# A change to a kernel

A Trainium2 kernel in raw Bass for eight cores. Each change is traced through the code before it is run; then its result is given, and at the end why.

## The reference

~~~python
import jax, jax.numpy as jnp
from jax import lax
import numpy as np
D_MODEL = 1024
BATCH = 8
SEQ = 2048
DEPTH = 1
DEC_BATCH = 128
DEC_SEQ = 1
PAST_LEN = 16384
PAGE_SIZE = 128
N_META = 16
POOL_WINDOWS = (2, 4, 8, 16)
N_POOL_GROUPS = len(POOL_WINDOWS)
POOL_WIDTH = D_MODEL // 2
POOL_GC = POOL_WIDTH // N_POOL_GROUPS
POOL_OUT_GC = D_MODEL // N_POOL_GROUPS
POOL_BUF = max(POOL_WINDOWS) - 1
CONV_WIDTH = D_MODEL // 2
CONV_W = 3
D_FF = 2816
EPS = 1e-6
IN_SIZES = (POOL_WIDTH, CONV_WIDTH, CONV_WIDTH, CONV_WIDTH, D_MODEL, D_MODEL)
IN_SPLITS = tuple(int(s) for s in np.cumsum(IN_SIZES)[:-1])
IN_TOTAL = int(sum(IN_SIZES))
kernel_name = "pool_shortconv_gated_hybrid_step"
def rmsnorm(x, g):
    xf = x.astype(jnp.float32)
    y = xf * lax.rsqrt(jnp.mean(xf * xf, axis=-1, keepdims=True) + EPS)
    return (y * g.astype(jnp.float32)).astype(x.dtype)
def causal_dwconv(x, buf, w):
    T = x.shape[1]
    xp = jnp.concatenate([buf.astype(x.dtype), x], axis=1)
    y = xp[:, 0:T] * w[0]
    for k in range(1, CONV_W):
        y = y + xp[:, k:k + T] * w[k]
    return y, xp[:, T:]
def multiscale_pool(u, buf, pos0, w_pool, scale):
    B, T, _ = u.shape
    up = jnp.concatenate([buf.astype(u.dtype), u], axis=1)
    cs = jnp.cumsum(up.astype(jnp.float32), axis=1)
    cs = jnp.pad(cs, ((0, 0), (1, 0), (0, 0)))
    hi = cs[:, POOL_BUF + 1:POOL_BUF + 1 + T]
    pos = (pos0 + jnp.arange(T)).astype(jnp.int32)
    uf = u.astype(jnp.float32)
    outs = []
    for g, w in enumerate(POOL_WINDOWS):
        sl = slice(g * POOL_GC, (g + 1) * POOL_GC)
        lo = cs[:, POOL_BUF + 1 - w:POOL_BUF + 1 - w + T, sl]
        cnt = jnp.minimum(w, pos + 1).astype(jnp.float32)[None, :, None]
        outs.append((hi[..., sl] - lo) / cnt - uf[..., sl])
    pooled = jnp.stack(outs, axis=2).astype(u.dtype)
    mixed = jnp.einsum('btgc,gco->btgo', pooled, w_pool).reshape(B, T, D_MODEL)
    return mixed * scale, up[:, T:]
def trunk_layer(x, pos0, buf_pool, buf_conv, buf_ffn, w_in, w_pool, pool_scale, w_conv,
                w_conv_out, w_o, w_up, w_ffn_conv, w_down, g_pre_mix, g_post_mix,
                g_pre_ffn, g_post_ffn):
    h = rmsnorm(x, g_pre_mix)
    z = h @ w_in
    u, v, bg, cg, ga, gb = jnp.split(z, IN_SPLITS, axis=-1)
    a, new_pool = multiscale_pool(u, buf_pool, pos0, w_pool, pool_scale)
    cv, new_conv = causal_dwconv(cg * v, buf_conv, w_conv)
    b = (bg * cv) @ w_conv_out
    merged = jax.nn.sigmoid(ga) * a + jax.nn.sigmoid(gb) * b
    x = x + rmsnorm(merged @ w_o, g_post_mix)
    h = rmsnorm(x, g_pre_ffn)
    upc, new_ffn = causal_dwconv(h @ w_up, buf_ffn, w_ffn_conv)
    gate, val = jnp.split(upc, 2, axis=-1)
    y = (jax.nn.silu(gate) * val) @ w_down
    x = x + rmsnorm(y, g_post_ffn)
    return x, new_pool, new_conv, new_ffn
def setup_inputs(seed: int = 0) -> dict:
    key = jax.random.key(seed)
    ks = jax.random.split(key, 20)
    f32 = jnp.float32
    nrm = lambda k, shape, s: jax.random.normal(k, shape, f32) * s
    return {
        "x_prompt": nrm(ks[0], (BATCH, SEQ, D_MODEL), 1.0),
        "x_sample": nrm(ks[1], (DEC_BATCH, DEC_SEQ, D_MODEL), 1.0),
        "state_pool": nrm(ks[2], (DEPTH, DEC_BATCH, POOL_BUF, POOL_WIDTH), 1.0),
        "state_conv": nrm(ks[3], (DEPTH, DEC_BATCH, CONV_W - 1, CONV_WIDTH), 1.0),
        "state_ffn": nrm(ks[4], (DEPTH, DEC_BATCH, CONV_W - 1, 2 * D_FF), 1.0),
        "meta_tokens": nrm(ks[5], (N_META, D_MODEL), 1.0),
        "w_in": nrm(ks[6], (DEPTH, D_MODEL, IN_TOTAL), D_MODEL ** -0.5),
        "w_pool": nrm(ks[7], (DEPTH, N_POOL_GROUPS, POOL_GC, POOL_OUT_GC), POOL_GC ** -0.5),
        "pool_scale": 1.0 + nrm(ks[8], (DEPTH, D_MODEL), 0.05),
        "w_conv": nrm(ks[9], (DEPTH, CONV_W, CONV_WIDTH), CONV_W ** -0.5),
        "w_conv_out": nrm(ks[10], (DEPTH, CONV_WIDTH, D_MODEL), CONV_WIDTH ** -0.5),
        "w_o": nrm(ks[11], (DEPTH, D_MODEL, D_MODEL), D_MODEL ** -0.5),
        "w_up": nrm(ks[12], (DEPTH, D_MODEL, 2 * D_FF), D_MODEL ** -0.5),
        "w_ffn_conv": nrm(ks[13], (DEPTH, CONV_W, 2 * D_FF), CONV_W ** -0.5),
        "w_down": nrm(ks[14], (DEPTH, D_FF, D_MODEL), D_FF ** -0.5),
        "g_pre_mix": 1.0 + nrm(ks[15], (DEPTH, D_MODEL), 0.05),
        "g_post_mix": 1.0 + nrm(ks[16], (DEPTH, D_MODEL), 0.05),
        "g_pre_ffn": 1.0 + nrm(ks[17], (DEPTH, D_MODEL), 0.05),
        "g_post_ffn": 1.0 + nrm(ks[18], (DEPTH, D_MODEL), 0.05),
    }
def reference(x_prompt, x_sample, state_pool, state_conv, state_ffn, meta_tokens, w_in, w_pool,
              pool_scale, w_conv, w_conv_out, w_o, w_up, w_ffn_conv, w_down, g_pre_mix,
              g_post_mix, g_pre_ffn, g_post_ffn):
    meta = jnp.broadcast_to(meta_tokens.astype(x_prompt.dtype)[None], (BATCH, N_META, D_MODEL))
    xp = jnp.concatenate([meta, x_prompt], axis=1)
    xs = x_sample
    zp_pool = jnp.zeros((BATCH, POOL_BUF, POOL_WIDTH), xp.dtype)
    zp_conv = jnp.zeros((BATCH, CONV_W - 1, CONV_WIDTH), xp.dtype)
    zp_ffn = jnp.zeros((BATCH, CONV_W - 1, 2 * D_FF), xp.dtype)
    pp, pc, pf, sp, sc, sf = [], [], [], [], [], []
    for l in range(DEPTH):
        params = (w_in[l], w_pool[l], pool_scale[l], w_conv[l], w_conv_out[l], w_o[l], w_up[l],
                  w_ffn_conv[l], w_down[l], g_pre_mix[l], g_post_mix[l], g_pre_ffn[l],
                  g_post_ffn[l])
        xp, np_, nc_, nf_ = trunk_layer(xp, 0, zp_pool, zp_conv, zp_ffn, *params)
        pp.append(np_); pc.append(nc_); pf.append(nf_)
        xs, ns_p, ns_c, ns_f = trunk_layer(xs, PAST_LEN, state_pool[l], state_conv[l],
                                           state_ffn[l], *params)
        sp.append(ns_p); sc.append(ns_c); sf.append(ns_f)
    y_prompt = xp[:, N_META:]
    y_sample = xs
    return (y_prompt, y_sample, jnp.stack(pp), jnp.stack(pc), jnp.stack(pf),
            jnp.stack(sp), jnp.stack(sc), jnp.stack(sf))
~~~

## The kernel

This version passes the check below. Parts that the changes do not touch are left out, as marked.

~~~python
import numpy as np
import concourse.bass as bass
import concourse.mybir as mybir
from concourse.bass_utils import run_bass_kernel_spmd
F32 = mybir.dt.float32
BF16 = mybir.dt.bfloat16
AF = mybir.ActivationFunctionType
ALU = mybir.AluOpType
AX = mybir.AxisListType
NCORES = 8
NS = 16
D = 1024
KC = 8
DFF = 2816
FC = 22
EPS = 1e-6
WINS = (2, 4, 8, 16)
NTOK = 2080
TA = (512, 392, 392, 392, 392)
OA = (0, 512, 904, 1296, 1688)
NTA = 5
NMX = 512
NA = 392
SCA = NA - NS
TB_N = (448, 464, 448, 448, 256)
OB = (0, 448, 912, 1360, 1808)
NTB = 5
NB = 464
FH = FC // 2
HW = FH * 128
JORD = [j for i in range(FH) for j in (i, FH + i)]
NBL = TB_N[-1]
# ... lines 33 to 39 stand in the diff
C_WF = 52
C_IC = 184
C_EPS = 248
FSEQ = (("v", 0), ("c", 0), ("v", 1), ("c", 1), ("u", 0), ("v", 2), ("c", 2), ("b", 0),
        ("b", 1), ("v", 3), ("c", 3), ("b", 2), ("u", 1), ("b", 3), ("u", 2), ("u", 3))
NRAW = (7, 7)
M0, M1 = 9, 12
# ... lines 47 to 51 left out
class _Op:
    __slots__ = ("idx", "eng", "fn", "dma", "deps", "sig", "sem", "val", "dur", "byts", "pri",
                 "start", "end", "succ", "nd", "tab", "flt", "off")
class Sched:
# ... lines 56 to 60 left out
    def add(self, eng, fn, r=(), w=(), dma=False, dur=0.0, byts=0, pri=0, tab=None, after=(), flt=False):
# ... lines 62 to 64 left out
        op.pri, op.off = 0.0, pri
        op.sig, op.sem, op.val, op.tab, op.flt = False, None, 0, tab, flt
        raw, oth = set(), set()
        lw, rd = self.last_w, self.readers
        rt, wt = self._tok(r), self._tok(w)
        for t in rt:
            if t in lw:
                raw.add(lw[t])
# ... lines 73 to 83 left out
        deps = set(raw)
# ... lines 85 to 239 left out
    def emit(self, eng, e):
        known = {}
        ops = self.ops
        for op in self.seqs[eng]:
            need = {}
            for d in op.deps:
                dop = ops[d]
                k = id(dop.sem)
                if k not in need or need[k][1] < dop.val:
                    need[k] = (dop.sem, dop.val, dop.end)
# ... lines 250 to 259 left out
def build_nc():
    from contextlib import ExitStack
    nc = bass.Bass("TRN2", target_bir_lowering=False)
    def din(name, shape):
        return nc.dram_tensor(name, list(shape), F32, kind="ExternalInput").ap()
    def dout(name, shape):
        return nc.dram_tensor(name, list(shape), F32, kind="ExternalOutput").ap()
# ... lines 267 to 279 left out
    y_last = dout("y_last", [NBL, D])
# ... lines 281 to 286 left out
    w_dns = nc.dram_tensor("w_dns", [5, 4, 128, HW], BF16).ap()
    xtok = nc.dram_tensor("xtok", [NBL, D], F32).ap()
# ... lines 289 to 291 left out
    big = stack.enter_context(nc.sbuf_tensor("big", [128, SBW], F32))
    ps = stack.enter_context(nc.psum_tensor("ps", [128, 4096], F32))
    class Buf:
        def __init__(self, off, n, width, bf16=False):
            self.off, self.n, self.width, self.bf16 = off, n, width, bf16
            self.cw = width // 2 if bf16 else width
            assert off % GR == 0 and self.cw % GR == 0, (off, self.cw)
            self.words = n * self.cw
            self.end = off + self.words
            assert self.end <= SBW, self.end
            flat = big[:, off:off + self.words]
            if bf16:
                flat = flat.bitcast(BF16)
            self.flat = flat
            self.ap = flat.rearrange("p (c n) -> p c n", c=n)
        def t(self, c0=0, n=None):
            n = self.n - c0 if n is None else n
            return ("sb", self.off + c0 * self.cw, n * self.cw)
    class Alloc:
        def __init__(self, lo):
            self.o = lo
        def __call__(self, n, width, bf16=False):
            b = Buf(self.o, n, width, bf16)
# ... lines 315 to 317 left out
    CSTB = com(1, 256)
# ... lines 319 to 322 left out
    SD = com(3, NMX)
# ... lines 324 to 330 left out
    def per_tile(n, bf16, offs):
        return [Buf(o, n, TA[t], bf16) for t, o in enumerate(offs)]
    al = Alloc(A0)
    o_merged = al(KC, NMX, True).off
    o_gt = al(4, NMX).off
    o_h1 = al(KC, NA, True).off
    POOLB = al(4, NMX, True)
    BGCVB = al(4, NMX, True)
    o_h0 = al(KC, NMX, True).off
    o_h2s = al(KC, NA, True).off
    UW, PW = NMX + 16, NMX + 8
    U = al(4, UW)
    P = al(4, PW)
    o_cv = al(2, NMX).off
    o_pt = al(2, UW).off
    F_END = al.o
    o_x = al(KC, NMX).off
    o_r = o_cv + 5 * NA + 32 + KC * NA
# ... lines 349 to 357 stand in the diff
    H2S = [XSQ2[0]] + per_tile(KC, True, [o_h2s] * NTA)[1:4] + [XSQ2[4]]
    MERGED = per_tile(KC, True, [o_merged] * NTA)
    RAW = [MERGED[0], Buf(o_gt, KC, NA, True)]
    PS = [(1, 0), (1, 2)] + [(0, None)] * 3
    H = per_tile(KC, True, [o_h1 if t % 2 else o_h0 for t in range(NTA)])
    GT = per_tile(4, False, [o_gt] * NTA)
    POOLED = per_tile(4, True, [POOLB.off, o_h2s] + [POOLB.off] * 3)
    BGCV = per_tile(4, True, [BGCVB.off, POOLED[1].end] + [BGCVB.off] * 3)
    CV = [Buf(o_cv, 2, NMX), Buf(o_r, 3, NA)] + [Buf(o_cv, 3, NA)] * 3
    PT = [Buf(o_pt, 2, UW), Buf(CV[1].end, 2, NA + 16)] + [Buf(CV[2].end, 2, NA + 16)] * 3
    assert PT[2].end <= X[2].off and BGCV[1].end <= U.off and PT[1].end <= R[0].end
    ST_POOL = Buf(o_h2s, 4, 15 * NS)
    class Blocks:
        def __init__(self, offs):
            self.b = [Buf(o, 1, KC * 128, True) for o in offs]
        def ap(self, i):
            return self.b[i].ap[:, 0, :]
        def t(self, i):
            return self.b[i].t()
    BW = KC * 64
    NMID = 12
    NR, NW = 3, 4
    W_UP = Blocks([W0 + BW * i for i in range(16)] + [U.off + BW * i for i in range(NMID)] +
                  [W0 + BW * (16 + i) for i in range(16)])
    assert U.off + BW * NMID <= F_END
    DW = FC * 64
    ring = Alloc(W_POOL.off)
    W_DN = [ring(1, FC * 128, True) for _ in range(4)]
    WQ = {(4, 1): Buf(W0, 4, HW, True), (0, 0): Buf(W0 + 2 * DW, 4, HW, True),
          (4, 0): Buf(W0 + 16 * BW + 1024, 4, HW, True), (0, 1): Buf(W_DN[2].off, 4, HW, True)}
# ... lines 388 to 390 left out
    bl = Alloc(GT[4].end)
    h2a = bl(KC, TB_N[0] + 8, True)
    assert Y.end <= h2a.off and h2a.end <= POOLB.off
    STG = Buf(bl.o, 1, 200)
    assert STG.end <= POOLB.off
    TB.append(bl(2, NB))
    g0 = bl(FC, TB_N[0], True)
    assert h2a.off >= GT[4].end and g0.end <= U.off, (h2a.off, g0.end)
    bl = Alloc(U.off + BW * NMID)
    g1 = bl(FC, NB, True)
# ... lines 401 to 408 stand in the diff
    assert SB5.end <= W_DN[3].end
    bl = Alloc(XSQ2[4].end)
    h2b = bl(KC, NB + 8, True)
    PRE = Buf(h2b.off + 800, 44, NS)
    PREW = Buf(ST_CONV.off - 44 * NS, 44, NS)
    H2, G = [h2a, h2b], [g0, g1]
    ST_FFN = Buf(h2b.off, 44, 2 * NS)
    assert ST_FFN.end <= PREW.off and PRE.end <= h2b.end <= ST_CONV.off
    TAIL = Buf(h2b.off, 1, 44 * 18)
    assert XSQ2[0].end <= ST_CONV.off
    bl = Alloc(U.off)
    X3 = [Buf(W0 + 4 * DW, 4, TB_N[3]), bl(4, TB_N[3])]
    assert X3[0].end <= W0 + 16 * BW
    G4B = bl(1, D)
    XTOK = [bl(1, D), Buf(W0 + 16 * BW, 1, D)]
    YTOK = [bl(1, D), bl(1, D)]
    JUNK = bl(1, 512, True)
    assert bl.o <= U.off + BW * NMID
    ROWS = (0, 4, 1, 5, 2, 6, 3, 7)
    VSUM = {4: ((1, 0), (1, 1), ALU.add), 3: ((0, 0), (0, 1), ALU.add), 2: ((0, 0), (1, 1), ALU.add),
            1: ((0, 1), (1, 1), ALU.subtract), 0: ((0, 0), (1, 0), ALU.subtract)}
    def wdn_load(s):
        m, buf = ROWS[s], W_DN[s % NW]
        wload(buf, w_dn[m:m + 1], 0, after=[last_pe[0]])
    def wdn_store(s):
        m, buf = ROWS[s], W_DN[s % NW]
        sp_dma(w_dnb[m], buf.flat, [buf.t()], [("wdb", m)], 128 * FC * 128 * 2, after=[last_pe[0]])
    st_rr = [0]
    def wsum(m):
        bufs = [W_DN[(2 * m + i) % NW] for i in range(2)]
        for v, ((r0, h0), (r1, h1), op) in VSUM.items():
            for c, (lo, n) in enumerate(((0, HW),) if m < 2 else ((0, 768), (768, HW - 768))):
                o = WST[m // 2][st_rr[0] % len(WST[m // 2])]
                st_rr[0] += 1
                i0, i1 = (bufs[r].flat[:, h * HW + lo:h * HW + lo + n] for r, h in ((r0, h0), (r1, h1)))
                dve(lambda e, o=o, i0=i0, i1=i1, op=op, n=n: e.tensor_tensor(out=o.flat[:, 0:n], in0=i0, in1=i1, op=op),
                    [x.t() for x in (bufs[r0], bufs[r1])], [o.t()], n, rate=2.0, after=[last_pe[0]])
                sp_dma(w_dns[v, m, :, lo:lo + n], o.flat[:, 0:n], [o.t()], [("wds", v, m, c)], 128 * n * 2)
    STEPS = [(p, md) for p in "FGABCDE" for md in range(2)]
    WSRC = {"A": 2, "B": 1, "E": 0, "F": 4, "G": 3}
    QSRC = {"C": (4, 1), "D": (0, 0)}
    RING = [(t, p, md) for t in range(1, NTB - 1) for p, md in STEPS if t < NTB - 2 or p in WSRC]
# ... lines 451 to 459 left out
    def sw_load(s):
        if s >= len(RING):
            return
        _, p, md = RING[s]
        buf = W_DN[s % NR]
        src, dep = w_src(p, md)
        sp_dma(buf.flat.rearrange("p (m c) -> p m c", m=2), src, dep, [buf.t()], 128 * 2 * HW * 2, after=[last_pe[0]])
    def q_load(r0, o, md):
        buf = WQ[(r0, o)]
# ... lines 469 to 472 left out
    def bank(b, n, lo=0):
        return ps[:, b * 512 + lo:b * 512 + n]
    S = Sched()
    bank_rr = [0]
    SB = 7
# ... lines 478 to 481 left out
    KCST = CSTB.t()
    def act(fn, r, w, n, psum=False, ap=0, **k):
        return S.add("act", fn, r, w, dur=n / 1.2 + (170 if psum else 200) + 93 * ap, **k)
    def dve(fn, r, w, n, psum=False, stt=False, rate=1.0, **k):
        S.add("dve", fn, r, w, dur=n / (0.96 * rate) + 155 + (55 if stt else 0), **k)
    def pool_tt(fn, r, w, n, **k):
        S.add("pool", fn, r, w, dur=n * 2.17 + 100, **k)
    last_pe = [None]
# ... lines 490 to 498 left out
    def sp_dma(out, in_, r, w, byts, pri=0, after=()):
        return S.add("sp", lambda e: e.dma_start(out=out, in_=in_), r, w, dma=True, byts=byts, pri=pri, after=after)
    def pool_dma(out, in_, r, w, byts, acc=False, mx=4096, pri=0, after=()):
        if acc:
            return S.add("pool", lambda e: e.dma_start(out=out, in_=in_, accum_op=ALU.add, max_dma_last_dim=mx),
                         r, w, dma=True, byts=byts, pri=pri, after=after)
        return S.add("pool", lambda e: e.dma_start(out=out, in_=in_, max_dma_last_dim=mx), r, w, dma=True,
                     byts=byts, pri=pri, after=after)
    BL = KC * 128
    def wload(buf, src, m, after=()):
        rows, per = buf.n // src.shape[0], src.shape[2]
        return pool_dma(buf.flat[:, m * per:(m + 1) * per], src[m], [], [buf.t(m * rows, rows)], 128 * per * 4, mx=2048,
                        after=after)
    up_next = [0]
    def wup(n):
        i, hi = up_next[0], min(44, up_next[0] + n)
        up_next[0] = hi
        for k in range(i, hi):
            pool_dma(W_UP.ap(k), w_up[k], [], [W_UP.t(k)], 128 * BL * 4, mx=2048, after=[last_pe[0]])
    def load_x(t, parts, after=()):
        st, N = 4 // parts, TA[t]
        return [sp_dma(X[t].flat[:, q * st * 2 * N:(q + 1) * st * 2 * N].rearrange("p (c n) -> p c n", c=st),
                       xT[t][q * st:(q + 1) * st].rearrange("c p n -> p c n"),
                       [], [X[t].t(2 * q * st, 2 * st)], 128 * 2 * st * N * 4, after=after) for q in range(parts)]
    HSB = Buf(ST_CONV.off - 180, 1, 180)
    HS = HSB.ap[:, 0, 0:176].rearrange("p (j h c) -> p j h c", h=2, c=2)
    assert h2b.end <= HSB.off
# ... lines 526 to 529 left out
    def sums(sq, n, lo=0, flt=2500.0):
        pe([(bank(SB, n, lo), ONES, sq.ap[:, r, lo:n]) for r in range(2)], [ONESB.t(), sq.t(0, 2)], [("ps", SB)], n - lo, flt=flt)
    def ln_exp(i, n, sq=None, lo=0, ps_out=False, pri=0, after=()):
        s = SD.ap[:, i, lo:n]
        out, tok = (bank(SB, n, lo), ("ps", SB)) if ps_out else (s, SD.t(i, 1))
        act(lambda e: e.activation(out=s, in_=bank(SB, n, lo), func=AF.Ln, bias=cc(C_EPS)),
            [("ps", SB), "eps"], [SD.t(i, 1)], n, psum=True, ap=1, tab="ln", pri=pri, after=after)
        if sq is None:
            act(lambda e: e.activation(out=out, in_=s, func=AF.Exp, scale=-0.5), [SD.t(i, 1)], [tok], n, tab="ln", pri=pri)
            return
        s2 = SD.ap[:, sq, lo:n]
        act(lambda e: e.activation(out=s2, in_=s, func=AF.Exp, scale=-0.5), [SD.t(i, 1)], [SD.t(sq, 1)], n, tab="ln")
        act(lambda e: e.activation(out=s, in_=s, func=AF.Exp, scale=-1.0), [SD.t(i, 1)], [SD.t(i, 1)], n, tab="ln")
    def rstd(sq, i, sq2, n, lo=0, flt=2500.0):
        tree(sq, n)
        sums(sq, n, lo, flt=flt)
        ln_exp(i, n, lo=lo, sq=sq2)
    def prenorm_sq(t, q):
        sq = H[t]
        N = TA[t]
        act(lambda e: e.activation(out=sq.ap[:, 2 * q:2 * q + 2, 0:N], in_=X[t].ap[:, 2 * q:2 * q + 2, :], func=AF.Square),
            [X[t].t(2 * q, 2)], [sq.t(2 * q, 2)], 2 * N)
    def prenorm(t):
        for q in range(4):
            prenorm_sq(t, q)
        rstd(H[t], *(PS[t] if t > 1 else PS[t][::-1]), TA[t])
        for k in range(KC):
            prenorm_h(t, k)
    def prenorm_h(t, k):
        hb = H[t]
        dve(lambda e: e.scalar_tensor_tensor(out=hb.ap[:, k, :], in0=X[t].ap[:, k, :], scalar=cc(C_G1 + k),
                                             in1=SD.ap[:, PS[t][0], 0:TA[t]], op0=ALU.mult, op1=ALU.mult),
            [X[t].t(k, 1), SD.t(PS[t][0], 1), KCST], [hb.t(k, 1)], TA[t], stt=True)
    def lo_of(t, lo):
        return lo if t == 0 else 0
    def win_group(t, jj, b, lo, hb, k0=0, k1=KC):
        N = TA[t]
        wb = W_IN.ap[:, jj, :].rearrange("p (k c) -> p k c", k=KC)
        pe([(bank(b, N, lo), wb[:, k, :], hb.ap[:, k, lo:N]) for k in range(k0, k1)], [W_IN.t(jj, 1), hb.t(k0, k1 - k0)],
           [("ps", b)], N - lo, start=k0 == 0, stop=k1 == KC)
    cv_rr = [0] * NTA
    cv_of = {}
    def conv_c(t, c):
        last = t == NTA - 1
        N, lo = TA[t], lo_of(t, LO)
# ... lines 575 to 581 left out
        act(lambda e: e.activation(out=cv, in_=p[:, 2 + lo:2 + N], func=AF.Copy, scale=cc(C_WC + c)),
            [P.t(c, 1), KCST], [T], N, ap=1)
        for k in (1, 2):
            dve(lambda e, k=k: e.scalar_tensor_tensor(out=cv, in0=p[:, 2 + k + lo:2 + k + N], scalar=cc(C_WC + 4 * k + c),
                                                      in1=cv, op0=ALU.mult, op1=ALU.add),
                [P.t(c, 1), T, KCST], [T], N, stt=True)
        if last:
            cs = cb.ap[:, s, SCA:NA]
            sc = ST_CONV.ap[:, c, :].rearrange("p (r s) -> p r s", r=2)
            dve(lambda e: e.tensor_scalar(out=cs, in0=sc[:, 0, :], scalar1=cc(C_WC + c), scalar2=None, op0=ALU.mult),
                [ST_CONV.t(), KCST, T], [T], NS)
            dve(lambda e: e.scalar_tensor_tensor(out=cs, in0=sc[:, 1, :], scalar=cc(C_WC + 4 + c), in1=cs,
                                                 op0=ALU.mult, op1=ALU.add), [ST_CONV.t(), KCST, T], [T], NS)
            dve(lambda e: e.scalar_tensor_tensor(out=cs, in0=p[:, 4 + SCA:4 + NA], scalar=cc(C_WC + 8 + c), in1=cs,
                                                 op0=ALU.mult, op1=ALU.add), [P.t(c, 1), KCST, T], [T], NS)
        else:
            act(lambda e: e.activation(out=p[:, 2:4], in_=p[:, N + 2:N + 4], func=AF.Copy), [P.t(c, 1)], [P.t(c, 1)], 2)
    def pool_c(t, c):
        last = t == NTA - 1
        N, lo = TA[t], lo_of(t, LO)
# ... lines 602 to 617 left out
        dve(lambda e: e.scalar_tensor_tensor(out=po[:, lo:N], in0=cur[:, 16 + lo:W], scalar=1.0 / w, in1=u[:, 16 + lo:W],
                                             op0=ALU.mult, op1=ALU.subtract), [ct, U.t(c, 1)], [pd.t(c, 1)], N, stt=True)
        tm = RED.ap[:, c, :]
        if t == 0 and w > LO:
            dve(lambda e: e.tensor_tensor(out=tm[:, lo:16], in0=cur[:, 16 + lo:32],
                                          in1=CST[:, C_IC + 16 * c + lo:C_IC + 16 * c + 16],
                                          op=ALU.mult), [ct, KCST], [RED.t(c, 1)], NS)
            dve(lambda e: e.tensor_tensor(out=po[:, lo:16], in0=tm[:, lo:16], in1=u[:, 16 + lo:32], op=ALU.subtract),
                [RED.t(c, 1), U.t(c, 1), pd.t(c, 1)], [pd.t(c, 1)], NS)
        if last:
            dve(lambda e: e.tensor_tensor(out=tm, in0=tm, in1=u[:, 16 + SCA:W], op=ALU.add),
                [RED.t(c, 1), U.t(c, 1)], [RED.t(c, 1)], NS)
            dve(lambda e: e.scalar_tensor_tensor(out=po[:, SCA:NA], in0=tm, scalar=1.0 / w, in1=u[:, 16 + SCA:W],
                                                 op0=ALU.mult, op1=ALU.subtract),
# ... lines 632 to 634 left out
    def load_states():
        sp_dma(ST_POOL.flat.rearrange("p (c n) -> p c n", c=4), st_pool_d, [], [ST_POOL.t()], 128 * 960 * 4,
               after=[wo[7]])
        sp_dma(ST_CONV.flat, st_conv_d, [], [ST_CONV.t()], 128 * 128 * 4, after=[wo[7]])
        for c, w in enumerate(WINS):
# ... lines 640 to 643 left out
            else:
                dve(lambda e, c=c, w=w, sp_c=sp_c: e.tensor_reduce(
                    out=RED.ap[:, c, :], in_=sp_c[:, 16 - w:15, :].rearrange("p r s -> p s r"), axis=AX.X, op=ALU.add),
                    [ST_POOL.t(c, 1)], [RED.t(c, 1)], NS * w)
    cv_wait, cv_free = [[] for _ in range(NTA)], [x.n for x in CV]
    def conv_ready(t):
        while cv_wait[t] and cv_free[t]:
            cv_free[t] -= 1
            conv_c(t, cv_wait[t].pop(0))
    def F_lo(t, i):
        return lo_of(t, {"u": 0, "b": LO}.get(FSEQ[i][0], LOP))
    def F_block(t, i, b=None):
        kind, c = FSEQ[i]
        N, lo = TA[t], F_lo(t, i)
# ... lines 658 to 664 stand in the diff
            if raw:
                dve(lambda e: e.tensor_tensor(out=pv, in0=src, in1=SD.ap[:, PS[t][1], lo:N], op=ALU.mult),
                    [("ps", b), SD.t(PS[t][1], 1)], [P.t(c, 1)], N)
            else:
                act(lambda e: e.activation(out=pv, in_=src, func=AF.Copy), [("ps", b)], [P.t(c, 1)], N, psum=True)
        elif kind == "c":
            pv = P.ap[:, c, 4 + lo:4 + N]
            dve(lambda e: e.tensor_tensor(out=pv, in0=src, in1=pv, op=ALU.mult), [("ps", b), P.t(c, 1)], [P.t(c, 1)], N)
            cv_wait[t].append(c)
            conv_ready(t)
        elif kind == "u":
            u = U.ap[:, c, 16:16 + N]
            if raw:
                dve(lambda e: e.tensor_tensor(out=u, in0=src, in1=SD.ap[:, PS[t][0], 0:N], op=ALU.mult),
                    [("ps", b), SD.t(PS[t][0], 1)], [U.t(c, 1)], N)
# ... lines 680 to 682 left out
        else:
            bg, cb, s = BGCV[t], CV[t], cv_of[(t, c)]
            dve(lambda e: e.tensor_tensor(out=bg.ap[:, c, lo:N], in0=src, in1=cb.ap[:, s, lo:N], op=ALU.mult),
# ... lines 686 to 688 left out
    def small_states():
        sg = STG.ap[:, 0, :]
        for lo, n, src, buf in ((0, 15, U.ap[:, :, 16 + SCA - 15:16 + SCA], U), (60, 2, P.ap[:, :, 4 + SCA - 2:4 + SCA], P),
                                (68, NS, U.ap[:, :, 16 + SCA:16 + NA], U), (132, NS, P.ap[:, :, 4 + SCA:4 + NA], P)):
            S.add("pool", lambda e, lo=lo, n=n, src=src: e.tensor_copy(
                out=sg[:, lo:lo + 4 * n].rearrange("p (c n) -> p c n", c=4), in_=src), [buf.t()], [STG.t()], dur=250)
        sp_dma(o_small, sg[:, 0:196], [STG.t()], ["o1"], 128 * 196 * 4)
# ... lines 696 to 700 left out
    def gates(t, m):
        N, lo = TA[t], lo_of(t, LO)
        out = []
        for i in range(2):
            b, g = next_bank(), gt()
            win_group(t, 16 + 2 * m + i, b, lo, H[t])
            act(lambda e, b=b, g=g: e.activation(out=GT[t].ap[:, g, lo:N], in_=bank(b, N, lo), func=AF.Sigmoid),
# ... lines 708 to 710 left out
    def merge(t, m, ga, gb):
        N, lo = TA[t], lo_of(t, LO)
# ... lines 713 to 716 left out
        pe([(bank(bp, N, lo), W_POOL.ap[:, m, :], pd.ap[:, m // 2, lo:N])], [W_POOL.t(m, 1), pd.t(m // 2, 1)], [("ps", bp)],
           N - lo)
        dve(lambda e: e.scalar_tensor_tensor(out=A_, in0=bank(bp, N, lo), scalar=cc(C_PS + m), in1=A_, op0=ALU.mult,
                                             op1=ALU.mult), [("ps", bp), G_.t(ga, 1), KCST], [G_.t(ga, 1)], N, stt=True)
        wc = W_CO.ap[:, m, :].rearrange("p (k c) -> p k c", k=4)
        pe([(bank(bo, N, lo), wc[:, k, :], bg.ap[:, k, lo:N]) for k in range(4)], [W_CO.t(m, 1), bg.t()], [("ps", bo)], N - lo)
# ... lines 723 to 727 left out
        N, lo = TA[t], lo_of(t, LO)
# ... lines 729 to 732 left out
        N, lo = TA[t], lo_of(t, LO)
# ... lines 734 to 739 left out
        for k0, k1 in ((0, 6), (6, 7), (7, 8)):
# ... lines 741 to 754 left out
        N, lo = TA[t], lo_of(t, LO)
# ... lines 756 to 778 left out
        N, lo = TA[t], lo_of(t, LO)
# ... lines 780 to 791 left out
    def load_h2(t):
        lo, n = T0B + OB[t] - 2, TB_N[t] + 2
        hb = H2[t % 2]
# ... lines 795 to 798 left out
    def pair(t, q):
        j = JORD[q]
        last = t == NTB - 1
        hb, gb = H2[t % 2], G[t % 2]
# ... lines 803 to 819 left out
        for bk, hs, tk in pieces:
            if t:
                act(lambda e, bk=bk, hs=hs: e.activation(out=bk[:, :, 0:2], in_=hs, func=AF.Copy), [("hs", j)], tk, 4)
        for bk, hs, tk in pieces:
# ... lines 824 to 826 left out
        for b, fj, tt, tok in hv:
# ... lines 828 to 843 left out
    def sample_cols(lo, hi, pri=0):
# ... lines 845 to 853 left out
        tok = [("sm", h, lo) for h in range(2)]
        own = [YTOK[1].t()] if lo == 0 else []
        for h in range(2):
# ... lines 857 to 860 left out
            dve(lambda e, h=h, o=o: e.tensor_tensor(out=o, in0=o, in1=pr[:, h, :, lo:hi, :], op=ALU.add), [tok[h], PRE.t()], [tok[h]], n,
                pri=pri)
# ... lines 863 to 904 left out
    def wdown(t, i):
# ... lines 906 to 923 left out
        src = bank(b, N).rearrange("p (m c) -> p m c", m=2)
        def y(r2, half):
            return Y.ap[:, r2 + 2 * md:r2 + 2 * md + 2, half * h:half * h + h], [("sb", Y.off + (r2 + 2 * md + x) * Y.cw + half * h, h)
                                                                                 for x in range(2)]
        def put(r2, half, scale=1.0):
            o, tk = y(r2, half)
            act(lambda e: e.activation(out=o, in_=src, func=AF.Copy, scale=scale), [("ps", b)], tk, N, psum=True)
        def acc(r2, half, op):
            o, tk = y(r2, half)
            dve(lambda e: e.tensor_tensor(out=o, in0=o, in1=src, op=op), [("ps", b)] + tk, tk, N)
# ... lines 934 to 947 left out
        elif p == "D":
# ... lines 949 to 952 left out
        if p in "DE":
            first = p == "D" and md == 0
            r0, m0 = 0 if first else 2, (4 if p == "E" else 0) + 2 * md
            act(lambda e: e.activation(out=YSQ.ap[:, r0:r0 + 2, 0:N], in_=Y.ap[:, m0:m0 + 2, 0:N], func=AF.Square),
                [Y.t(m0, 2)], [YSQ.t(r0, 2)], 2 * N)
            if not first:
                dve(lambda e: e.tensor_tensor(out=YSQ.ap[:, 0:2, 0:N], in0=YSQ.ap[:, 0:2, 0:N], in1=YSQ.ap[:, 2:4, 0:N],
                                              op=ALU.add), [YSQ.t()], [YSQ.t(0, 2)], 2 * N, rate=2.0)
    def epi_y(t):
        N = TB_N[t]
        last = t == NTB - 2
        sums(YSQ, N, flt=1000.0 if last else 2500.0)
        ln_exp(0, N, ps_out=True, pri=-104e3 if last else 0, after=silu if last else ())
        lo = T0B + OB[t]
        for q in (0, 2, 1, 3):
            for m in (2 * q, 2 * q + 1):
                dve(lambda e, m=m: e.scalar_tensor_tensor(out=Y.ap[:, m, 0:N], in0=Y.ap[:, m, 0:N], scalar=cc(C_G4 + m),
                                                          in1=bank(SB, N), op0=ALU.mult, op1=ALU.mult),
                    [Y.t(m, 1), ("ps", SB), KCST], [Y.t(m, 1)], N, stt=True, pri=-102e3 if last else -8000.0)
            if last:
                y2, x2 = Y.ap[:, 2 * q:2 * q + 2, 0:N], X3[q // 2].ap[:, 2 * (q % 2):2 * (q % 2) + 2, 0:N]
                tt = dve if q % 2 else pool_tt
                tt(lambda e, y2=y2, x2=x2: e.tensor_tensor(out=y2, in0=y2, in1=x2, op=ALU.add),
                   [Y.t(2 * q, 2), X3[q // 2].t(2 * (q % 2), 2)], [Y.t(2 * q, 2)], 2 * N, after=[prod[0]], pri=-90e3)
                sp_dma(yT[:, 2 * q:2 * q + 2, lo:lo + N], y2, [Y.t(2 * q, 2)], [("yo", t, q)], 128 * 2 * N * 4)
                continue
# ... lines 979 to 993 stand in the diff
        col = lambda i: RED.ap[:, :, :].rearrange("p a b -> p (a b)")[:, 4 * i:4 * i + 1]
        ctk = lambda i: ("sb", RED.off + 4 * i, 4)
        nx = [0]
        def new():
            nx[0] += 1
            return nx[0] - 1
        for u, groups in enumerate((((1, 0, 4), (0, 0, 4)), ((1, 0, 4), (0, 0, 2), (0, 2, 4)))):
            bias = None
            for gi, (h, m0, m1) in enumerate(groups):
                n = 128 * (m1 - m0)
                c0 = 512 * h + 128 * m0
                b = next_bank()
                out = bank(b, n).rearrange("p (m c) -> p m c", c=128)
                ks = [2 * i + (x ^ h) for x in range(2) for i in range(FH)]
                cuts = [0, FH, FC]
                if u == 0 and gi == 0:
                    ks = list(range(1, 15, 2)) + list(range(0, 16, 2)) + list(range(15, FC))
                    cuts = [0, 7, 15] + list(range(16, FC + 1))
                for a, z in zip(cuts, cuts[1:]):
                    x = ks[a] % 2
                    wq = WQ[(4 * h, x)]
                    pe([(out, gb.ap[:, k, 128 * u:128 * u + 128], wq.ap[:, m0:m1, 64 * (k - x):64 * (k - x) + 128]) for k in ks[a:z]],
                       [wq.t(m0, m1 - m0)] + [("sb", gb.off + k * gb.cw + 64 * u, 64) for k in ks[a:z]], [("ps", b)], n,
                       start=a == 0, stop=z == FC)
                lastg = gi == len(groups) - 1
                sc = new()
# ... lines 1020 to 1029 stand in the diff
                                                                      scalar2=None, op0=ALU.add),
                        [ctk(sc)] + ([] if bias is None else [ctk(bias)]), [ctk(o)], 1)
                    bias = o
            r = new()
            l = new()
            act(lambda e, l=l, sc=sc, p=bias: e.activation(out=col(l), in_=col(sc), func=AF.Ln, bias=col(p)),
                [ctk(sc), ctk(bias)], [ctk(l)], 1, ap=1, tab="ln")
            act(lambda e, l=l, r=r: e.activation(out=col(r), in_=col(l), func=AF.Exp, scale=-0.5), [ctk(l)], [ctk(r)], 1, tab="ln")
            for c0, n in ((512, 512), (0, 512)):
                yk, xk = YTOK[u].ap[:, 0, c0:c0 + n], XTOK[u].ap[:, 0, c0:c0 + n]
                tk = ("sb", YTOK[u].off + c0, n)
                dve(lambda e, yk=yk, xk=xk, r=r: e.scalar_tensor_tensor(out=yk, in0=yk, scalar=col(r), in1=xk, op0=ALU.mult,
                                                                        op1=ALU.add),
                    [tk, ctk(r), XTOK[u].t()], [tk], n, stt=True)
                sp_dma(y_last[128 * u:128 * u + 128, c0:c0 + n], yk, [tk], [("yl", u, c0)], 128 * n * 4)
    def pre_ffn_load():
        sp_dma(ST_FFN.flat, st_ffn_d, [], [ST_FFN.t()], 128 * 1408 * 4, after=[last_pe[0]])
    def pre_ffn():
        st = ST_FFN.flat.rearrange("p (c r s) -> p c r s", c=44, r=2)
# ... lines 1049 to 1051 left out
        S.add("pool", lambda e: e.tensor_tensor(out=st[:, :, 0, :], in0=st[:, :, 0, :], in1=w0b, op=ALU.mult),
              [ST_FFN.t(), KCST], [ST_FFN.t()], dur=du, after=[last_pe[0]])
        S.add("pool", lambda e: e.tensor_tensor(out=st[:, :, 1, :], in0=st[:, :, 1, :], in1=w1b, op=ALU.mult),
              [ST_FFN.t(), KCST], [ST_FFN.t()], dur=du, after=[last_pe[0]])
        S.add("pool", lambda e: e.tensor_tensor(out=PREW.ap, in0=st[:, :, 0, :], in1=st[:, :, 1, :], op=ALU.add),
              [ST_FFN.t()], [PREW.t()], dur=du)
        sp_dma(pre_d, PREW.flat, [PREW.t()], ["pre"], 128 * 44 * NS * 4)
    def warm(n):
        pe([(bank(6, 128), ONES, ONES)] * n, [ONESB.t()], [("ps", 6)], 128)
    N0 = TA[0]
    PARTS0 = ((0, 2), (2, 2), (4, 2), (6, 1), (7, 1))
    xs0 = []
    for q, (k, m) in enumerate(PARTS0):
        xs0.append(sp_dma(X[0].ap[:, k:k + m, :], xT[0][k:k + m].rearrange("c p n -> p c n"), [], [X[0].t(k, m)],
                          128 * m * N0 * 4, pri=-2e6 + 4e4 * q))
        if q == 0:
            sp_dma(CST, cst, [], [KCST], 128 * 256 * 4, pri=-2e6 + 2e4)
    S.add("pool", lambda e: e.memset(ONES, 1.0 / D), [], [ONESB.t()], dur=200, pri=-1e6)
    S.add("pool", lambda e: e.memset(U.ap[:, :, 0:16], 0.0), [], [U.t()], dur=150, pri=-1e6)
    S.add("dve", lambda e: e.memset(cc(C_EPS), EPS), [KCST], ["eps"], dur=100)
    warm(60)
    for i in range(16):
        wload(W_IN, w_in, i, after=[xs0[0 if i < 6 else 1]] if i > 3 else [])
    wload(W_POOL, w_pool, 0, after=[xs0[1]])
# ... lines 1076 to 1078 left out
        wload(W_CO, w_co, m, after=[xs0[1]])
    for q in range(4):
        pool_dma(X[1].flat[:, 2 * q * NA:2 * (q + 1) * NA], xT[1][q], [], [X[1].t(2 * q, 2)],
                 128 * 2 * NA * 4, after=[xs0[1]])
    b0 = [next_bank() for _ in range(4)]
    for k, m in PARTS0:
        act(lambda e, k=k, m=m: e.activation(out=XSQ2[0].ap[:, k:k + m, :], in_=X[0].ap[:, k:k + m, :], func=AF.Square),
            [X[0].t(k, m)], [XSQ2[0].t(k, m)], m * N0)
# ... lines 1087 to 1113 left out
    seq = [(0, i) for i in range(NRAW[0], M0)] + [(1, i) for i in range(NRAW[1])] + [(0, i) for i in range(M0, M1)]
    for i in range(NRAW[1], 16):
        j = M1 + i - NRAW[1]
        seq += [(1, i)] + ([(0, j)] if j < 16 else [])
    bs = {}
    for t, i in seq:
        if (t, i) == (1, 0):
            bs = {(1, c): next_bank() for c in range(4)}
            for k0, k1 in ((0, 4), (4, 6), (6, 8)):
                for (_, c), b in bs.items():
                    win_group(1, c, b, F_lo(1, c), RAW[1], k0, k1)
        F_block(t, i, bs.get((t, i)))
    L = NTA - 1
# ... lines 1127 to 1142 left out
    load_x(2, 2, after=[wo[7]])
# ... lines 1144 to 1163 left out
        if i == 4:
            WO(L - 1)
            epi(L - 1)
    small_states()
    B(L)
    WO(L, split=True, hook=lambda: wup(1))
    load_h2(0)
# ... lines 1171 to 1177 stand in the diff
                                                   (4, 0, 1))]
    last_loads += [lambda q=q: sp_dma(X3[q].ap, yT[:, 4 * q:4 * q + 4, lo3:lo3 + TB_N[3]],
                                      [("y", a, q) for a in tiles_a(lo3, lo3 + TB_N[3])], [X3[q].t()], 128 * 4 * TB_N[3] * 4,
# ... lines 1181 to 1187 stand in the diff
        if t == 0:
            epi(L)
            load_h2(1)
        if t == 1:
            assert up_next[0] == 44
        if t == NTB - 1:
            sp_dma(PRE.flat, pre_d, ["pre"], [PRE.t()], 128 * 44 * NS * 4, pri=-15000.0)
        for j in range(FC):
            pair(t, j)
            if t == 0:
                wup(1)
            if 22 * t + j in EPX:
                epi_x(L, EPX.index(22 * t + j))
            if t == 0 and j in (12, 14, 16, 18):
                wdn_load((j - 12) // 2)
            if t == 1 and j in (0, 2):
# ... lines 1204 to 1216 stand in the diff
                    wdown(t - 1, i)
                    if SUMAT[t].get(i):
                        sumb(t - 1, SUMAT[t][i])
            if t > 0 and j == EPY[t - 1]:
                epi_y(t - 1)
            if t == 2 and j == 10:
                sp_dma(o_pool_sa, st_pool_d[:, :, NS:15 * NS], [], ["o3"], 128 * 896 * 4, after=[last_pe[0]])
                sp_dma(o_conv_st, st_conv_d, [], ["o5"], 128 * 128 * 4, after=[last_pe[0]])
            if t == 3 and j == 10:
                sp_dma(o_ffn_st, st_ffn_d, [], ["o7"], 128 * 1408 * 4, after=[last_pe[0]])
# ... lines 1227 to 1233 left out
    sample_cols(9, FH, -100e3)
    epi_y(NTB - 2)
    sp_dma(o_ffn_tail, TAIL.ap[:, 0, :], [("tail", j) for j in range(44)] + [TAIL.t()], ["o8"], 128 * 792 * 4)
# ... lines 1237 to 1241 left out
    with nc.Block() as block:
        @block.tensor
        def _(e):
            S.emit("pe", e)
        @block.scalar
        def _(e):
            S.emit("act", e)
        @block.vector
        def _(e):
            S.emit("dve", e)
        @block.gpsimd
        def _(e):
            S.emit("pool", e)
        @block.sync
        def _(e):
# ... lines 1257 to 1259 left out
def _blk(w, nk):
    K, C = w.shape
    return np.ascontiguousarray(w.reshape(nk, 128, C // 128, 128).transpose(1, 2, 0, 3))
def _vec(v):
    return v.reshape(-1, 128).T
_NC_CACHE = {}
def kernel(x_prompt, x_sample, state_pool, state_conv, state_ffn, meta_tokens, w_in, w_pool,
# ... lines 1267 to 1292 left out
    cst[:, C_WC:C_WC + 12] = wc.reshape(3, 4, 128).transpose(2, 0, 1).reshape(128, 12)
    wf = np.asarray(w_ffn_conv, f)[0]
    cst[:, C_WF:C_WF + 132] = wf.reshape(3, 44, 128).transpose(2, 0, 1).reshape(128, 132)
# ... lines 1296 to 1298 left out
    shared = {
        "w_in": np.ascontiguousarray(win_b.reshape(128, 32, -1).transpose(1, 0, 2)),
        "w_pool": np.ascontiguousarray(wpool_b.reshape(128, 1, -1).transpose(1, 0, 2)),
        "w_co": np.ascontiguousarray(wco_b.reshape(128, 8, -1).transpose(1, 0, 2)),
        "w_o": np.ascontiguousarray(wo_b.reshape(128, 8, -1).transpose(1, 0, 2)),
        "w_up": np.ascontiguousarray(wup_b.reshape(128, 44, -1).transpose(1, 0, 2)),
        "w_dn": np.ascontiguousarray(wdn_b.reshape(128, 8, -1).transpose(1, 0, 2)),
        "cst": cst,
        "g4": np.ascontiguousarray(np.broadcast_to(np.asarray(g_post_ffn, f)[0], (128, D))),
    }
    in_maps = []
    for b in range(NCORES):
        sl = slice(NS * b, NS * b + NS)
        X = np.concatenate([meta_tokens, x_prompt[b], x_sample[sl, 0]], axis=0)
        xt = X.reshape(NTOK, KC, 128).transpose(2, 1, 0)
        m = dict(shared)
        for t in range(NTA):
            m["xT%d" % t] = np.ascontiguousarray(
                xt[:, :, OA[t]:OA[t] + TA[t]].reshape(128, 4 if t else 8, -1).transpose(1, 0, 2))
        m["st_pool"] = np.ascontiguousarray(
            state_pool[0, sl].reshape(NS, 15, 4, 128).transpose(3, 2, 1, 0).reshape(128, 4, 15 * NS))
        m["st_conv"] = np.ascontiguousarray(
            state_conv[0, sl].reshape(NS, 2, 4, 128).transpose(3, 2, 1, 0).reshape(128, -1))
        m["st_ffn"] = np.ascontiguousarray(
            state_ffn[0, sl].reshape(NS, 2, 44, 128).transpose(3, 2, 1, 0).reshape(128, -1))
# ... lines 1324 to 1327 left out
    res = run_bass_kernel_spmd(nc, in_maps, core_ids=list(range(NCORES)))
    outs = res.results
    NSAMP = NS * NCORES
    y_prompt = np.zeros((B, 2048, D), f)
    y_sample = np.zeros((NSAMP, 1, D), f)
    nsp_p = np.zeros((1, B, 15, 512), f)
    nsc_p = np.zeros((1, B, 2, 512), f)
    nsf_p = np.zeros((1, B, 2, 2 * DFF), f)
    nsp_s = np.zeros((1, NSAMP, 15, 512), f)
    nsc_s = np.zeros((1, NSAMP, 2, 512), f)
    nsf_s = np.zeros((1, NSAMP, 2, 2 * DFF), f)
    for b in range(NCORES):
# ... lines 1340 to 1346 stand in the diff
        nsp_p[0, b] = sm[:, 0:60].reshape(128, 4, 15).transpose(2, 1, 0).reshape(15, 512)
        nsc_p[0, b] = sm[:, 60:68].reshape(128, 4, 2).transpose(2, 1, 0).reshape(2, 512)
        tail = r["o_ffn_tail"].reshape(128, 44, 18)
        nsf_p[0, b] = tail[:, :, 0:2].transpose(2, 1, 0).reshape(2, 2 * DFF)
        nsf_s[0, sl, 1] = tail[:, :, 2:18].transpose(2, 1, 0).reshape(NS, 2 * DFF)
        nsf_s[0, sl, 0] = r["o_ffn_st"].reshape(128, 44, 2, NS)[:, :, 1, :].transpose(2, 1, 0).reshape(NS, 2 * DFF)
        nsp_s[0, sl, 0:14] = r["o_pool_sa"].reshape(128, 4, 14, NS).transpose(3, 2, 1, 0).reshape(NS, 14, 512)
        nsp_s[0, sl, 14] = sm[:, 68:132].reshape(128, 4, NS).transpose(2, 1, 0).reshape(NS, 512)
        nsc_s[0, sl, 0] = r["o_conv_st"].reshape(128, 4, 2, NS)[:, :, 1, :].transpose(2, 1, 0).reshape(NS, 512)
        nsc_s[0, sl, 1] = sm[:, 132:196].reshape(128, 4, NS).transpose(2, 1, 0).reshape(NS, 512)
    return (y_prompt, y_sample, nsp_p, nsc_p, nsf_p, nsp_s, nsc_s, nsf_s)
~~~

## The check

Each version is built for the chip and then run in the instruction-level simulator with its race detector on. The run must end, and the outputs must be finite and agree with the reference within bounds. A version can fail by a data race, a semaphore race, a deadlock, NaN or inf, wrong values, a read of memory that it has not written, or a refusal by the build. The simulator fills memory that was never written with NaN and refuses most reads of bytes that still belong to an earlier tile. The race detector takes semaphore waits and drains, with what follows from them, as order. Queue order serves between TensorE's matmuls and transposes, except in the row-tile case below; on another engine it does not order a compute instruction's write after an earlier compute instruction's read, whatever the distance. It also counts as data races, when nothing orders them, two engines on one PSUM bank and 32-partition quadrant, reads included; two matmuls from different row tiles of one tiling mode into one bank and quadrant; and two Pool instructions in which different Q7 cores both read or both write the same 16 partitions, the cores being counted from each operand's start partition. A wait on an engine's compute instruction covers its earlier compute instructions. Most reads of SBUF or PSUM bytes last written under another tensor's name are refused, padding included.

## Change 1, to the kernel above

~~~diff
--- before.py
+++ after.py
@@ -33,7 +33,7 @@
 T0B = 16
 LO = T0B - 2
 LOP = LO - 2
-SBW = 52568
+SBW = 53080
 GR = 4
 C_G1, C_G2, C_G3, C_G4, C_PS = 0, 8, 16, 24, 32
 C_WC = 40
@@ -349,9 +349,10 @@
     o_sq2 = o_r + KC * NMX
     assert o_sq2 >= al.o
     al.o = o_sq2 + KC * NMX // 2
-    al.o = SBW - 8 * NS
+    XB = Buf(SBW - 512, 8, 64)
+    al.o = XB.off - 8 * NS
     ST_CONV = al(4, 2 * NS)
-    assert al.o <= SBW, al.o
+    assert al.o <= XB.off, al.o
     X = per_tile(KC, False, [o_x, W_O.off] + [o_cv + 5 * NA + 32] * 3)
     R = per_tile(KC, False, [o_r] + [X[2].end] * 4)
     XSQ2 = per_tile(KC, True, [o_sq2] + [R[1].end] * 4)
@@ -401,8 +402,8 @@
     YSQ = bl(4, NB, True)
     TB.append(Buf(SD.off + NMX, 2, NB))
     SA = Buf(XSQ2[4].end - FH * NB // 4, FH, NB // 2, True)
-    XTR = [Buf(o, 1, NBL) for o in (R[4].end, YSQ.end, R[4].off + 4 * NA)]
-    assert XTR[0].end <= SA.off and YSQ.off >= XTR[2].end and XTR[1].end <= R[4].end and YSQ.end >= R[4].off + 7 * NA
+    XTR = [(Buf(R[4].end, 8, 192), 0), (XB, 6)]
+    assert XTR[0][0].end <= XSQ2[4].end and YSQ.end <= R[4].end and YSQ.off >= R[4].off + 4 * NA
     WST = [Buf(Y.off + HW // 2 * i, 1, HW, True) for i in range(5)], [Buf(R[4].end + 384 * i, 1, 768, True) for i in range(4)]
     assert WST[0][4].end <= Y.end and WST[1][3].end <= SA.end and Y.end <= GT[4].end
     SB5 = Buf(W_DN[3].off, FH, NB // 2, True)
@@ -658,7 +659,10 @@
         raw = t < 2 and i < NRAW[t]
         if b is None:
             b = next_bank()
-            win_group(t, i, b, lo, RAW[t] if raw else H[t])
+            hb, cut = (RAW[t], KC) if raw else (H[t], 4 if (t, i) == (0, NRAW[0]) else KC)
+            for k0, k1 in ((0, cut), (cut, KC)):
+                if k0 < k1:
+                    win_group(t, i, b, lo, hb, k0, k1)
         src = bank(b, N, lo)
         if kind == "v":
             pv = P.ap[:, c, 4 + lo:4 + N]
@@ -979,15 +983,20 @@
             pool_dma(yT[:, 2 * q:2 * q + 2, lo:lo + N], Y.ap[:, 2 * q:2 * q + 2, 0:N],
                      [Y.t(2 * q, 2)] + [("y", a, q // 2) for a in tiles_a(lo, lo + N)], [("yo", t, q)],
                      2 * 128 * 2 * N * 4, acc=True, mx=4096)
-    def x_tok(i, k):
-        sl = XTR[i % len(XTR)]
+    def x_tok(pos):
+        buf, first = XTR[pos >= 6]
+        w = buf.width // 32
+        k, tok = (pos + 4) % 8, ("xr", first)
         c0 = T0B + OB[NTB - 1] - OA[NTA - 1]
-        dve(lambda e: e.transpose(out=sl.ap[:, 0, :], in_=R[NTA - 1].ap[:, k, c0:c0 + NBL]), [R[NTA - 1].t(k, 1)], [sl.t()],
-            NBL, after=[last_pe[0]])
-        for b in range(4):
-            sp_dma(xtok[:, k * 128 + 32 * b:k * 128 + 32 * b + 32].rearrange("(c j) i -> j c i", j=32),
-                   sl.ap[32 * b:32 * b + 32, 0, :].rearrange("j (c i) -> j c i", i=32), [sl.t()], [("xt", k, b)],
-                   250e3)
+        o = buf.flat.rearrange("p (c g i) -> p c g i", c=8, i=32)[:, :, pos - first, :]
+        dve(lambda e: e.transpose(out=o, in_=R[NTA - 1].ap[:, k, c0:c0 + NBL].rearrange("p (c i) -> p c i", i=32)),
+            [R[NTA - 1].t(k, 1)] + ([tok] if pos > first else []),
+            [("xr", pos)] + ([buf.t()] if pos == first else []), NBL, after=[last_pe[0]])
+        if pos == first + w - 1:
+            for b in range(4):
+                sp_dma(xtok[:, b * 256 + 32 * first:b * 256 + 32 * (first + w)].rearrange("(c j) x -> j c x", j=32),
+                       buf.ap[32 * b:32 * b + 32], [buf.t()] + [("xr", x) for x in range(first, pos + 1)], [("xt", first, b)],
+                       32 * 8 * buf.width * 4)
     def down_last():
         t = NTB - 1
         gb = G[t % 2]
@@ -1020,10 +1029,11 @@
                 act(lambda e, b=b, n=n, sc=sc: e.activation(out=JUNK.ap[:, 0, 0:n], in_=bank(b, n), func=AF.Square,
                                                             scale=D ** -0.5, accum_out=col(sc)),
                     [("ps", b)], [JUNK.t(), ctk(sc)], n, psum=True)
-                yk = YTOK[u].ap[:, 0, c0:c0 + n]
-                tk = ("sb", YTOK[u].off + c0, n)
-                dve(lambda e, b=b, n=n, yk=yk, c0=c0: e.tensor_tensor(out=yk, in0=bank(b, n), in1=G4B.ap[:, 0, c0:c0 + n],
-                                                                      op=ALU.mult), [("ps", b), G4B.t()], [tk], n)
+                g0 = (4 * h + m0 + 4) % 8
+                mbi = lambda x: x.rearrange("p (m b i) -> p m b i", b=4, i=32)
+                yk = YTOK[u].ap[:, 0, :].rearrange("p (b g i) -> p g b i", b=4, i=32)[:, g0:g0 + m1 - m0]
+                dve(lambda e, b=b, n=n, yk=yk, c0=c0: e.tensor_tensor(out=yk, in0=mbi(bank(b, n)), in1=mbi(G4B.ap[:, 0, c0:c0 + n]),
+                                                                      op=ALU.mult), [("ps", b), G4B.t()], [YTOK[u].t()], n)
                 if not lastg:
                     o = new()
                     dve(lambda e, o=o, sc=sc, p=bias: e.tensor_scalar(out=col(o), in0=col(sc), scalar1=EPS if p is None else col(p),
@@ -1171,7 +1181,6 @@
     WD = [(8, 9, 11, 12, 14, 16, 18, 19), range(2, 16), (1, 2, 3, 4, 5, 6, 6, 7, 8, 9, 9, 10, 11, 12), (2, 3, 4, 5, 6, 7, 9, 10, 11, 13, 14, 15, 17, 18)]
     SUMAT = [{2: "A", 3: "B", 4: "C", 5: "D", 6: "E"}] * 4 + [{1: "A", 3: "B", 4: "C", 5: "D", 6: "E"}]
     EPY = (20, 17, 14, None)
-    XTJ = {0: 7, 1: 4, 3: 5, 4: 6, 7: 0, 9: 1, 11: 2, 13: 3}
     EPX = (14, 15, 16, 17, 18, 19, 20, 21)
     lo3 = T0B + OB[NTB - 2]
     last_loads = [lambda a=a: q_load(*a) for a in ((4, 1, 0), (4, 1, 1), (0, 0, 0), (0, 0, 1), (0, 1, 1), (0, 1, 0), (4, 0, 0),
@@ -1181,7 +1190,7 @@
                                       after=[last_pe[0]]) for q in range(2)]
     last_loads += [lambda: sp_dma(G4B.ap[:, 0, :], g4_d, [], [G4B.t()], 128 * D * 4, after=[last_pe[0]])]
     last_loads += [lambda u=u: sp_dma(XTOK[u].ap[:, 0, :], xtok[128 * u:128 * u + 128, :],
-                                      [("xt", k, b) for k in range(8) for b in range(4)], [XTOK[u].t()], 128 * D * 4,
+                                      [("xt", first, b) for _, first in XTR for b in range(4)], [XTOK[u].t()], 128 * D * 4,
                                       after=[last_pe[0]]) for u in range(2)]
     LAST = (6, 7, 9, 11, 12, 13, 17, 18, 14, 15, 16, 19, 20)
     for t in range(NTB):
@@ -1204,13 +1213,13 @@
                 for s in (j, j + 1):
                     wdn_store(s)
                 wsum(j // 2)
-            if t == 1 and j in XTJ:
-                x_tok(list(XTJ).index(j), XTJ[j])
+            if t == 1 and j < 8:
+                x_tok(j)
             for i in [i for i, x in enumerate(WD[t - 1]) if t > 0 and x == j]:
                 if t == 1:
                     wdown0(i)
-                    if i in (1, 3):
-                        wsum(2 + i // 2)
+                    if i in (4, 5):
+                        wsum(i - 2)
                     if i in (4, 5, 6):
                         sw_load(i - 4)
                 else:
@@ -1340,7 +1349,7 @@
         r = outs[b]
         sl = slice(NS * b, NS * b + NS)
         Y = np.concatenate([r["yT"].reshape(128, KC, NTOK - NBL).transpose(2, 1, 0).reshape(NTOK - NBL, D),
-                            r["y_last"].reshape(NBL, D)], axis=0)
+                            np.roll(r["y_last"].reshape(NBL, 4, 8, 32), 4, axis=2).transpose(0, 2, 1, 3).reshape(NBL, D)], axis=0)
         y_prompt[b] = Y[16:16 + 2048]
         y_sample[sl, 0] = Y[16 + 2048:]
         sm = r["o_small"]
~~~

### Trace

1. The hunks in order.
 - `SBW` goes 52568 to 53080.
 - `XB` takes the last 512 words, and `ST_CONV` is placed below it.
 - `XTR` becomes two staging buffers (8x192 words at `R[4].end`, and `XB`) with new asserts.
 - `F_block` splits the matmul group of (0, 7) at k=4.
 - `x_tok` transposes into strided slices and stores by four DMAs per buffer.
 - `down_last` writes `YTOK` in permuted column order.
 - `XTJ` goes, the `("xt", ...)` tokens change, and `x_tok(j)` runs for j < 8.
 - `wsum(2)` and `wsum(3)` move to i = 4 and 5.
 - The host unpermutes `y_last`.

2. Space. 53080 * 4 = 212320 bytes. The Trainium skill's SBUF page gives 224 KiB less 16 KiB of scratch, usable to about 212,800 bytes, so about 500 are left. `XB` starts at word 52568 (divisible by GR) and ends at 53080. `ST_CONV` starts at 52568 - 128 as before, so `HSB` and `PREW` do not move. Lines 289 to 291 are left out, so a small extra allocation cannot be excluded, but `big` is the only large one printed.

3. Placement of `XTR[0]`. In words from `U.off`:
 - `o_cv` = 2112 + 2080 = 4192.
 - `X[2]` is 6184 to 9320.
 - `R[4]` is 9320 to 12456.
 - `XSQ2[4]` is 12456 to 14024.
 - `XTR[0]` is 12456 to 13992, so the first new assert holds.
 - `g1` is 6144 to 11248 and `YSQ` is 11248 to 12176.
 - `YSQ.off >= R[4].off + 4*NA` reads 11248 >= 10888, and `YSQ.end <= R[4].end` reads 12176 <= 12456.
 All asserts hold. `XTR[0]` now overlaps `SA` (12748 to 14024) and all four `WST[1]` buffers.

4. Can `WST[1]` or `SA` be written while the staging is live? `XTR[0]` is filled at t=1, j=0..5. In that span `wsum(0)` and `wsum(1)` run at j=0 and 2 and use `WST[0]`, in `Y`. `wsum(2)` comes at i=4, where `WD[0][4]` = 14, and `wsum(3)` at j=16. The printed `sumb` calls start at t=2. In program order every overlapping writer follows the four DMAs, which read the whole `buf.t()`. This is also why `wsum` had to move: at its old j=9 and 12 it would still follow j=5, so both positions are sound.

5. Only pos == first writes `buf.t()`. Are transposes 1 to 5 invisible to other users? Each reads `("xr", first)`, so none runs before transpose 0, which carries the waits on the older users of those bytes. Each writes `("xr", pos)`, and the DMAs read all of `("xr", x)` for x in first..pos. A later `WST[1]` writer must wait for those DMAs as readers of `buf.t()`, and they waited for all six transposes. Both sides close. Positions 6 and 7 repeat this in `XB`, which has no other user.

6. Which values of `R[4]` are read? k = (pos+4)%8 gives rows 4, 5, 6, 7, 0, 1, 2, 3 at j=0..7. `EPX` ends at 21, in t=0, so all eight `epi_x` calls precede. `g1` pieces are 232 words; if piece q belongs to pair q, piece 13 (9160 to 9392) is the first to touch row 0, read at j=4. `YSQ` touches rows 4 to 7, and `wdown0` starts at j=8. The writers' tokens name memory ranges, so a reordered schedule keeps these as write-after-read.

7. Transpose shapes. c0 = 16 + 1808 - 1688 = 136 and 136 + 256 = 392, in bounds. Input is [128, 8, 32]. Output is [128, 8, 32] with outer step 192 or 64. Each 32-element run is one block row, and the vector page describes 32x32 blocks. Partition 32b+j, block c, element i receives token 32c+j, feature 128k+32b+i. Whether the builder's `transpose` takes a stepped three-dimensional operand is not stated by the Trainium skill; the operand stays within a normal pattern, but this remains a risk.

8. Store. `buf.ap[32b:32b+32]` is [32, 8, width]. The DRAM view is [32, 8, 32w], with w = 6 then 2. Triggers are pos = 5 and pos = 7. Column b*256 + 32*pos + i receives feature 128*((pos+4)%8) + 32b + i. First=0 covers 192 columns of each b and first=6 the remaining 64, so all 1024 are written once. Partition is dim 0 of the SBUF side, and every staged word was written. The `XTOK` loads name firsts 0 and 6 with b=0..3, which matches the stores.

9. `down_last`. g0 = (4h+m0+4)%8. For (1,0,4) it is 0, so slots 0..3. For (0,0,4) it is 4, so slots 4..7. For (0,0,2) it is 4 and for (0,2,4) it is 6. Output is [128, G, 4, 32] with steps 32, 256, 1; both inputs have the same shape and are contiguous, one in PSUM and one in SBUF. The DVE operand page describes the tensor-tensor layout as three 3-D patterns, and the free dims are three. The local `g0` hides the buffer `g0`, but the function reads `G` instead.

10. Does the final `scalar_tensor_tensor` see both groups' columns? Columns 512 to 1023 now mix slots of both groups. Each multiply writes the whole `YTOK[u].t()`, so the reader depends on the last multiply. A wait on it covers the earlier VectorE ones. `XTOK` and `YTOK` share one column order, so the sum pairs the right elements.

11. Host. `np.roll(..., 4, axis=2)` puts slot (k+4)%8 at k; the transpose (0,2,1,3) gives 128k + 32b + i. This inverts step 8 exactly.

12. `F_block`. Only (0, 7), since `NRAW[0]` = 7, has cut = 4: k 0..3 with start and no stop, then 4..7 with stop. Other blocks give (0, 8), and (8, 8) is skipped. Does something open the same bank between the halves? Both write `("ps", b)`, as the split groups of (1, c) do, and later users of b follow in token order. The bits are cleared once, by the first half, so the second accumulates.

13. Moved `wsum`. `wsum(2)` reads `W_DN[0]` and `[1]` at i=4, before `sw_load(0)` overwrites `W_DN[0]`. `wsum(3)` reads `[2]` and `[3]` at i=5, before `sw_load(1)` overwrites `W_DN[1]`; `sw_load(2)` comes at i=6. `RING[0]` is (1, F, 0), taking two m rows, by the `m=2` view rows 0 and 1, summed already. `RING[1]` is (1, F, 1), rows 2 and 3: `wsum(3)` is called just before it in the same trip, so its tokens exist. `wdown0` and `w_src` are left out, so when `wdn_load` runs for s = 4 to 7 is unseen.

14. Weighing. No ordering or index fault was found. The riskiest new access is the partly declared strided transpose into `XTR[0]`, over `WST[1]` and `SA`; it is closed by `[("xr", x) for x in range(first, pos + 1)]` in the DMA reads together with `buf.t()`. What remains is a builder refusal of the stepped transpose operand or of the margin of about 500 bytes. The forecast is a pass.

Verdict before the run: it passes the check (chance of passing: 82 in 100).

### Result

The version passed the check. It also gave the right result on a Trainium2 chip.

## Why change 1 passed

A near version produced NaN or inf:

~~~text
NonfiniteError: w_dns has 180224 nan elements, 50%
~~~

From that version to this one:

~~~diff
--- before.py
+++ after.py
@@ -561,5 +561,5 @@
         dve(lambda e: e.scalar_tensor_tensor(out=hb.ap[:, k, :], in0=X[t].ap[:, k, :], scalar=cc(C_G1 + k),
                                              in1=SD.ap[:, PS[t][0], 0:TA[t]], op0=ALU.mult, op1=ALU.mult),
-            [X[t].t(k, 1), SD.t(PS[t][0], 1), KCST], [hb.t(k, 1)], TA[t], stt=True, pri=2500.0 if t == 1 else 0)
+            [X[t].t(k, 1), SD.t(PS[t][0], 1), KCST], [hb.t(k, 1)], TA[t], stt=True)
     def lo_of(t, lo):
         return lo if t == 0 else 0
@@ -1219,6 +1219,6 @@
                 if t == 1:
                     wdown0(i)
-                    if i in (4, 6):
-                        wsum(i // 2)
+                    if i in (4, 5):
+                        wsum(i - 2)
                     if i in (4, 5, 6):
                         sw_load(i - 4)
~~~

The easiest place to break is the order of `wsum(i - 2)` and `sw_load(i - 4)` in the t=1 loop. `add` makes a read depend only on a writer already recorded: `if t in lw`. A load called before its `wsum` therefore gets no dependency on the stores. That rule comes from the code.

`RING[1]` is (1, F, 1), loaded by `sw_load(1)` at i=5, and `WSRC` maps F to sum 4. The passing lines `if i in (4, 5)` and `wsum(i - 2)` call `wsum(3)` at i=5, just before the load, so rows 2 and 3 of `w_dns[4]` have recorded writers.

The near version used `if i in (4, 6)` with `wsum(i // 2)`. There `wsum(2)` ran at i=4 and `wsum(3)` at i=6, one trip after `sw_load(1)`. One row holds 128 * 1408 = 180224 elements and the load reads two rows, so 180224 NaN at 50% is exactly one unwritten row. That is row 3: `wsum(2)` runs at i=4 in both versions, and only `wsum(3)`, which stores row 3, has moved. The message names `w_dns` but not the row, and the body of `w_src` is left out. The other hunk alters only a priority.

The staging over `WST[1]` and `SA` holds because the DMAs read `buf.t()` and every `("xr", x)`.

The trace in hindsight. The forecast was right. Step 13 decided it: "`wsum(3)` is called just before it in the same trip, so its tokens exist" is the exact protection that the near version lacked.

One false step. Step 4 says "This is also why `wsum` had to move", but the old places j=9 and 12 already follow the last staging transpose into `XTR[0]` at j=5, so no overlap shown there forces the move.

The result settles the builder's acceptance of the stepped `transpose` operand in step 7 and the margin of about 500 bytes in step 2. Step 6 guessed that piece q of `g1` belongs to pair q. Step 13 rested on the left-out `wdown0` and `w_src`.

To carry over. When loads that read a DRAM scratch tensor, or the calls that produce it, are moved in a builder that records dependencies in call order, check for each load that every row it reads already has its store recorded before the load is added.
